# A change to a kernel

A Trainium2 kernel in raw Bass. Each change is traced through the code before it is run; then its result is given, and at the end why.

## The inputs

From the reference program:

~~~python
D_MODEL = 1024
BATCH = 1
SEQ = 256
DEPTH = 1
N_HEADS = 8
HEAD_DIM = 64
ATTN_WIDTH = N_HEADS * HEAD_DIM
ROPE_THETA = 10000.0
MOBA_BLOCK = 256
MOBA_TOPK = 3
Q_CHUNK = 64
SSM_GROUP_SIZE = 16
SSM_GROUPS = 32
SSM_WIDTH = SSM_GROUPS * SSM_GROUP_SIZE
SSM_STATE = 64
DT_MIN = 0.001
DT_MAX = 0.1
IN_WIDTH = SSM_WIDTH + 3 * ATTN_WIDTH + 2 * D_MODEL
N_EXPERTS = 32
TOP_K = 4
D_FF = D_MODEL
SWIGLU_ALPHA = 1.702
SWIGLU_LIMIT = 7.0
MOE_BLOCK = 128
NORM_EPS = 1e-6
NEG_INF = -1e30
DEPTH_2 = 4
N_MIXERS = 3
N_CONV_LAYERS = (DEPTH_2 + 2) // 3
N_POOL_LAYERS = (DEPTH_2 + 1) // 3
N_ATTN_LAYERS = DEPTH_2 // 3
CONV_WIDTH = 3
POOL_WINDOWS = (2, 4, 8, 16)
N_POOL_GROUPS = len(POOL_WINDOWS)
POOL_GROUP_CH = D_MODEL // N_POOL_GROUPS
HEAD_DIM_2 = 128
N_HEADS_2 = D_MODEL // (2 * HEAD_DIM_2)
Q_BLOCK = 128
NUM_BUCKETS = 32
MAX_DISTANCE = 128
D_FF_2 = ((8 * D_MODEL // 3 + 255) // 256) * 256
EPS = 1e-6
_drawn_inputs = setup_inputs
def setup_inputs(seed=0):
    out = dict(first_inputs(seed))
    for name, value in second_inputs(seed + 1).items():
        if name != "x":
            out[name + "_2"] = value
    return out
def setup_inputs(seed=0):
    import zlib
    import numpy as np
    out = dict(_drawn_inputs(seed))
    spreads = {}
    factors = {'ssm_lam_re': 8.0, 'b_gate': 8.0, 'b_up': 8.0, 'b_down': 8.0, 'lambda_k1_2': 8.0}
    for name, (base, spread) in spreads.items():
        noise = np.random.default_rng([zlib.crc32(name.encode()), seed]).standard_normal(out[name].shape)
        drawn = base * np.exp(spread * noise) if base else spread * noise
        out[name] = jnp.asarray(drawn.astype(out[name].dtype))
    for name, factor in factors.items():
        out[name] = (out[name] * factor).astype(out[name].dtype)
    return out
~~~

## The kernel

This version passes the check below. Parts that the changes do not touch are left out, as marked.

~~~python
from contextlib import ExitStack
import numpy as np
import concourse.bass as bass
from concourse import mybir
ALU = mybir.AluOpType
ACT = mybir.ActivationFunctionType
AX_X = mybir.AxisListType.X
F32 = mybir.dt.float32
F32R = mybir.dt.float32r
I32 = mybir.dt.int32
P = 128
T = 256
TT = T // P
D = 1024
KC = D // P
SSM_W = 512
SC = SSM_W // P
GROUPS, STATE, GCH = 32, 64, 16
ST = GROUPS * STATE // P
HEADS, HD = 8, 64
E, TOPK, F = 32, 4, 1024
CAP = 128
HALF = 512
EXTRA = T * TOPK // CAP
# ... lines 25 to 30 stand in the diff
D_FF = 2816
FC2 = D_FF // 256
HEADS2, HD2 = 4, 128
BUCKETS = 32
LAMBDA_INIT = 0.8 - 0.6 * float(np.exp(-0.3 * 2))
POOL_WINDOWS = (2, 4, 8, 16)
PADW = 16
PIECE = 16 * P
SLOTS = 12
PRE_SLOTS = 8
RAW = 6
AHEAD = 4
EXPERT_PIECES = 12
FFN_PIECES = 3 * FC2
PI = float(np.pi)
# ... lines 46 to 64 left out
for _name, _w in (("ident", P), ("ones", P), ("before", P), ("rotate", P), ("causal", P), ("flip", P),
# ... lines 66 to 73 left out
    half, exact = BUCKETS // 2, BUCKETS // 4
# ... lines 75 to 78 left out
def constants():
# ... lines 80 to 84 left out
    put("ident", np.eye(P))
# ... lines 86 to 94 left out
    half = HD // 2
# ... lines 96 to 107 left out
        self.engine, self.sem, self.n, self.before = engine, sem, 0, 0
# ... lines 109 to 112 left out
PRE = [("w_ada", t) for t in range(24)] + [("w_in", t) for t in range(16)] + [("w_attn", 0), ("w_attn", 1), ("w_glu", 0),
       ("w_ssm", 0), ("w_ssm", 1)] + [("w_out", t) for t in range(4)]
N_ADA, N_PRE = 24, len(PRE)
GATE_AT, UP_AT, DOWN_AT = (0, 4), (2, 6), 8
# ... lines 117 to 121 left out
assert FFN_BODY == RAW and EXPERT_PIECES == 2 * RAW and FFN_HEAD + FFN_BODY * FFN_TRIPS == FFN_PIECES - FFN_TAIL
MIXER_H, FFN_H = (0, 0, 3, 5), (1, 2, 4, 6)
def late_fills(n):
    return n // RAW + (n % RAW >= AHEAD)
def shares(n):
    pool = sum(i % EXPERT_PIECES in POOL_PIECES for i in range(n + 1))
    return n + 1 - pool, pool
def build(nc, io):
    with ExitStack() as ctx:
        sems = {}
        def sem(name):
            if name not in sems:
                sems[name] = ctx.enter_context(nc.semaphore(name))
            return sems[name]
# ... lines 136 to 188 left out
        ident, ones = co("ident"), co("ones")
# ... lines 190 to 203 left out
        ff = view(4096, KC, T)
# ... lines 205 to 211 left out
        y_tok = view(12288, D)
        act_e, e_s, e_u, e_g = (view(13312 + n * HALF, HALF) for n in range(4))
        sel_w = view(15616, TT, CAP)
        sel_t = view(15872, T)
# ... lines 216 to 250 left out
        psum = ctx.enter_context(nc.psum_tensor("psum", [P, 8, 512], F32))
        def halves(b, n=1):
            return psum[:, b:b + n, :].rearrange("p a (m t) -> p (a m) t", t=T)
        full = [sem(f"weights_in{s}") for s in range(SLOTS)]
        late_full = [sem(f"late_weights_in{s}") for s in range(SLOTS)]
        pieces = sem("pieces_read")
# ... lines 257 to 263 left out
        def expert_low(engine, block_, n, b):
            block_.wait_ge(high_done, b * EXPERT_PIECES + (n + 1))
            low_part(engine, n).then_inc(pool_low if n % EXPERT_PIECES in POOL_PIECES else low_done, 1)
# ... lines 267 to 271 left out
        def _(sp):
# ... lines 273 to 279 left out
            with sp.Fori(1, N_ADA // PRE_SLOTS) as i:
                for s in range(PRE_SLOTS):
                    sp.wait_ge(pieces, i * PRE_SLOTS + (s + 1 - PRE_SLOTS))
                    sp.dma_start(ring[:, s, :], row("w_ada", i * PRE_SLOTS + s)).then_inc(full[s], 16)
            for n in range(N_ADA, N_PRE):
                name, t = PRE[n]
                sp.wait_ge(pieces, n + 1 - PRE_SLOTS)
                sp.dma_start(ring[:, n % PRE_SLOTS, :], io[name][t]).then_inc(full[n % PRE_SLOTS], 16)
            for n in range(RAW):
                sp.wait_ge(pieces, max(i for i in range(N_PRE) if i % PRE_SLOTS == n) + 1)
                sp.dma_start(ring[:, n, :], io["w_exp"][n]).then_inc(full[n], 16)
            for n in range(RAW, EXPERT_PIECES):
                sp.wait_ge(pieces, N_PRE + n + 1 - RAW)
                sp.dma_start(ring[:, n % RAW, :], io["w_exp"][n]).then_inc(full[n % RAW], 16)
            with sp.Fori(1, E) as e:
                for n in range(EXPERT_PIECES):
                    sp.wait_ge(pieces, e * EXPERT_PIECES + (N_PRE + n + 1 - RAW))
                    sp.dma_start(ring[:, n % RAW, :], row("w_exp", e * EXPERT_PIECES + n)).then_inc(full[n % RAW], 16)
            sp.wait_ge(sem("tables"), 1)
            blocks = sp.value_load(nblk[0:1, 0:1], min_val=E, max_val=E + EXTRA)
            with sp.If(blocks > E):
                with sp.Fori(E, blocks) as b:
                    e = sp.value_load(etab[0:1, bass.ds(b, 1)], min_val=0, max_val=E - 1)
                    for n in range(EXPERT_PIECES):
                        sp.wait_ge(pieces, b * EXPERT_PIECES + (N_PRE + n + 1 - RAW))
                        sp.dma_start(ring[:, n % RAW, :], row("w_exp", e * EXPERT_PIECES + n)).then_inc(full[n % RAW], 16)
            def load_late(n, name, t):
                if n < RAW:
                    sp.wait_ge(pieces, blocks * EXPERT_PIECES + (N_PRE + n + 1 - RAW))
                else:
                    sp.wait_ge(late, n + 1 - RAW)
                sp.dma_start(ring[:, n % RAW, :], io[name][t]).then_inc((full if n < AHEAD else late_full)[n % RAW], 16)
# ... lines 312 to 329 left out
        def _(pe):
            mm = nc.tensor.matmul
            turn = nc.tensor.transpose
# ... lines 333 to 357 left out
            with pe.Fori(0, N_ADA // PRE_SLOTS) as i:
                for s in range(PRE_SLOTS):
# ... lines 360 to 364 left out
                    last.then_inc(pieces, 1)
            def pair(src, ready=None):
# ... lines 367 to 376 left out
                last.then_inc(pieces, 1)
# ... lines 378 to 402 left out
            for half in range(2):
# ... lines 404 to 408 left out
                last.then_inc(pieces, 1)
            at["pair"] += 2
            ssm_in(1)
            for n in range(2 * SC):
# ... lines 413 to 415 left out
                mm(psum[:, 7, 0:T], co("rotate"), src[:, n % SC, :], start=True, stop=True).then_inc(sem("rope_turned"), 1)
            def attend(head):
# ... lines 418 to 421 left out
                for t, n in ((0, P), (1, 2 * P)):
                    out = psum[:, 7, t * P:t * P + n]
                    mm(out, q_a[rows, c, t * P:(t + 1) * P], k_a[rows, c, 0:n], start=t == 0, stop=False,
                       skip_group_check=True)
                    last = mm(out[:, n - P:n], ident, co("causal"), start=False, stop=True, skip_group_check=True)
                last.then_inc(sem("scores_done"), 1)
            def attend_out(head):
                c, half = head // 2, head % 2
                pe.wait_ge(sem("probs_ready"), head + 1)
                for n in range(3):
                    last = turn(psum[:, 7, n * P:(n + 1) * P], probs[:, n * P:(n + 1) * P], ident)
# ... lines 433 to 440 left out
                mm(out, v_a[:, 0, cols], probs_t[:, 0:2 * P], start=True, stop=False, skip_group_check=True)
                mm(out[:, P:2 * P], v_a[:, 1, cols], probs_t[:, 2 * P:3 * P], start=False, stop=True,
# ... lines 443 to 453 left out
            def quad(src, b):
                slot = next_slot()
                for m in range(4):
                    for k in range(SC):
                        last = mm(halves(b, 2)[:, m, :], blocks_of(slot)[:, m * SC + k, :], src[:, k, :],
                                  start=k == 0, stop=k == SC - 1)
                last.then_inc(pieces, 1)
# ... lines 461 to 478 left out
            for t in range(TT):
                for k in range(KC):
                    last = mm(psum[:, 2, t * E:(t + 1) * E], h[:, k, t * P:(t + 1) * P], pa("router_w", KC, E)[:, k, :],
# ... lines 482 to 484 left out
            for t in range(TT):
                for k in range(KC):
                    last = turn(psum[:, 4 + 2 * t + k // 4, (k % 4) * P:(k % 4 + 1) * P], h[:, k, t * P:(t + 1) * P], ident)
            last.then_inc(sem("h_turned"), 1)
            pe.wait_ge(sem("mask_ready"), 1)
            mm(psum[:, 3, 0:E], co("before"), msk[:, 0, :], start=True, stop=True)
            mm(psum[:, 3, E:2 * E], co("before"), msk[:, 1, :], start=True, stop=False)
            mm(psum[:, 3, E:2 * E], ones, msk[:, 0, :], start=False, stop=True)
            mm(psum[:, 3, 2 * E:3 * E], ones, msk[:, 0, :], start=True, stop=False)
            mm(psum[:, 3, 2 * E:3 * E], ones, msk[:, 1, :], start=False, stop=True).then_inc(sem("places_done"), 1)
            mm(psum[0:HEADS2, 0, 0:2 * T - 1], pa("rel_bias")[0:BUCKETS, :], co("bucket")[0:BUCKETS, :],
               start=True, stop=True)
            mm(psum[:, 1, 0:2], ones, lam2[:], start=True, stop=True).then_inc(sem("line_done"), 1)
            def gather():
                for m in range(KC):
                    out = psum[:, 6 + m // 4, (m % 4) * CAP:(m % 4 + 1) * CAP]
                    for t in range(TT):
                        for part in (h_high, h_low):
                            last = mm(out, part[:, t, m * P:(m + 1) * P], sel[:, t, :],
                                      start=t == 0 and part is h_high, stop=t == TT - 1 and part is h_low)
                last.then_inc(sem("gathered"), 1)
            def expert_weights(n, b):
# ... lines 507 to 509 left out
                else:
                    pe.wait_ge(low_done, b * (EXPERT_PIECES - len(POOL_PIECES)) + dve_n)
# ... lines 512 to 514 left out
            def add_bias(bank, at):
                return mm(psum[:, bank, :], picked_e[0:2 * E, :], bias[0:2 * E, at:at + HALF], start=True, stop=False)
            def hidden(which, half, b):
                bank = 2 * half + which
                add_bias(bank, which * F + half * HALF)
                for n in range(2):
                    w = expert_weights((GATE_AT, UP_AT)[which][half] + n, b)
# ... lines 522 to 524 left out
                    last.then_inc(pieces, 1)
            def turn_act(half, bank, b):
                pe.wait_ge(sem("act_ready"), b * 2 + (half + 1))
                for m in range(4):
                    last = turn(psum[:, bank, m * CAP:(m + 1) * CAP], act_e[:, m * P:(m + 1) * P], ident)
                last.then_inc(sem("act_turned"), 1)
            def down(n, b):
                w = expert_weights(DOWN_AT + n, b)
                for k in range(2):
                    for half in range(2):
                        last = product(psum[:, 4 + half, :], two(act_t, 2 * n + k),
# ... lines 536 to 549 stand in the diff
            pe.wait_ge(sem("line_read"), 2)
            blocks = pe.value_load(nblk[0:1, 0:1], min_val=E, max_val=E + EXTRA)
            pe.wait_ge(sem("h_tok_ready"), 4)
            pe.wait_ge(sem("bias_ready"), 1)
# ... lines 554 to 569 stand in the diff
                add_bias(5, 2 * F + HALF).then_inc(sem("bias_used"), 1)
# ... lines 571 to 587 stand in the diff
            norm_sums(0)
            def late_weights(n, more=0):
                if n < AHEAD:
                    dve_n, pool_n = shares(n)
                    if n in POOL_PIECES:
                        pe.wait_ge(pool_low, blocks * len(POOL_PIECES) + pool_n)
                    else:
                        pe.wait_ge(low_done, blocks * (EXPERT_PIECES - len(POOL_PIECES)) + dve_n)
                else:
                    pe.wait_ge(late_low, more + (n + 1 - AHEAD))
# ... lines 598 to 607 left out
            def late_pair(src, reader, ready=None):
                bank = bank_of_pair(reader)
                w = late_weights(at["late"])
                for k in range(KC):
                    if ready is not None:
                        pe.wait_ge(ready[0], ready[1] + k + 1)
                    for m in range(2):
                        last = product(halves(bank)[:, m, :], two(w, m * KC + k), two(src, k),
# ... lines 616 to 618 left out
            def pool_mixer():
                w = late_weights(at["late"])
                for g in range(len(POOL_WINDOWS)):
                    bank = bank_of_pair("pair_out")
                    pe.wait_ge(sem("cacc_low"), KC + 2 * g + 2)
                    for m in range(2):
                        for k in range(2):
                            last = product(halves(bank)[:, m, :], two(w, g * 4 + m * 2 + k), two(cacc2, 2 * g + k),
# ... lines 627 to 631 left out
            def diff_attention(ready):
# ... lines 633 to 647 left out
                def scores(n):
# ... lines 649 to 651 left out
                    for s in range(2):
                        out = halves(4 + n % 2)[:, s, :]
                        mm(out, q2[:, 2 * head + s, t * P:(t + 1) * P], k2[:, 2 * head + s, :], start=True, stop=False)
                        d = (1 - t) * P
                        last = mm(out, co("flip"), hank[:, head, d:d + T], start=False, stop=True)
# ... lines 657 to 659 left out
                for n in range(HEADS2 * TT):
# ... lines 661 to 664 left out
                    for kt in range(TT):
                        last = turn(psum[:, 6, kt * P:(kt + 1) * P], p2b[:, kt * P:(kt + 1) * P], ident)
# ... lines 667 to 670 left out
                    for ec in range(2):
                        out = halves(head % 2)[:, ec, t * P:(t + 1) * P]
                        for kt in range(TT):
                            last = mm(out, v2[:, kt, (2 * head + ec) * P:(2 * head + ec + 1) * P], p2t[:, kt, :],
                                      start=kt == 0, stop=kt == TT - 1)
                    last.then_inc(sem("o2_done"), 1)
                for head in range(HEADS2):
                    pe.wait_ge(sem("o2_ready"), head + 1)
                    for c in range(2):
                        last = mm(halves(2, 2)[:, head, :], ones, squares[:, 2 * head + c, :], start=c == 0, stop=c == 1)
                last.then_inc(sem("o2_sums"), 1)
            def ffn(layer):
                n0 = at["late"]
                it = layer * FC2
                def hidden_pair(n, i, buf, more=0, first=False):
                    for half in range(2):
                        w = late_weights(n + half, more)
                        for k in range(KC):
                            if first and half == 0:
                                pe.wait_ge(sem("late_h_low"), FFN_H[layer] * KC + k + 1)
                            for m in range(2):
                                last = product(halves(4 + 2 * half + buf)[:, m, :], two(w, m * KC + k), two(h2, k),
# ... lines 693 to 741 left out
        def _(act):
# ... lines 743 to 745 left out
            def rstd_of(b, dst=rstd):
# ... lines 747 to 750 left out
                step(go(lnv[:], psum[:, b, 0:T], ACT.Ln, bias=co("eps"), scale=1.0 / D))
                go(dst[:], lnv[:], ACT.Exp, scale=-0.5).then_inc(sem("rstd_ready"), 1)
# ... lines 753 to 764 left out
            go(cond_e[:], pa("c"), ACT.Exp, scale=-1.0).then_inc(sem("cond_exp"), 1)
# ... lines 766 to 782 left out
            def pair_out(dst, piece, fn=ACT.Copy, scale=1.0):
                act.wait_ge(pieces, piece + 1)
                go(dst, halves(at["pair"] % 2), fn, scale=scale).then_inc(sem("pair_read"), 1)
# ... lines 786 to 792 left out
            for t in range(TT):
                act.wait_ge(pieces, n)
                go(v_a[:, t, :], psum[:, t, :], ACT.Copy).then_inc(sem("pair_read"), 1)
            at["pair"] += 2
            def softmax_exp(head):
# ... lines 798 to 800 left out
                for t, m in ((0, P), (1, 2 * P)):
                    last = go(probs[:, t * P:t * P + m], psum[:, 7, t * P:t * P + m], ACT.Exp, bias=sng[:, t:t + 1],
                              scale=HD ** -0.5, accum_out=ssum[:, t:t + 1])
                last.then_inc(sem("exp_ready"), 1)
            def probs_out(head):
# ... lines 806 to 808 left out
                go(probs_t, psum[:, 7, 0:3 * P], ACT.Copy).then_inc(sem("probs_t_ready"), 1)
            for head in range(HEADS):
# ... lines 811 to 814 left out
                if head % 2:
                    act.wait_ge(sem("attn_done"), head + 1)
                    go(y_a[:, head // 2, :], psum[:, 6, 0:T], ACT.Copy).then_inc(sem("attn_read"), 1)
            act.wait_ge(sem("gelu_arg"), 1)
            go(s_wim, s_wre, ACT.Exp, scale=-2.0 * float(np.sqrt(2.0 / np.pi))).then_inc(sem("gelu_exp"), 1)
            act.wait_ge(pieces, n + 3)
            act.wait_ge(sem("gelu_ready"), 1)
            go(s_wre, halves(0, 2), ACT.Exp, scale=-1.0).then_inc(sem("glu_exp"), 1)
# ... lines 823 to 838 left out
            act.wait_ge(sem("h_turned"), 1)
            for t in range(TT):
                for half in range(2):
                    go(h_high[:, t, half * 512:(half + 1) * 512], psum[:, 4 + 2 * t + half, :], ACT.Copy
                       ).then_inc(sem("h_tok_high"), 1)
            act.wait_ge(sem("line_done"), 1)
            go(line[:, 0:2 * T - 1], psum[0:HEADS2, 0, 0:2 * T - 1], ACT.Copy).then_inc(sem("line_read"), 1)
            go(lam_e[:], psum[:, 1, 0:2], ACT.Exp).then_inc(sem("line_read"), 1)
            act.wait_ge(sem("line_read"), 2)
            act.dma_start(line_dram.ap()[:, 0:2 * T - 1], line[:, 0:2 * T - 1]).then_inc(sem("line_out"), 16)
# ... lines 849 to 856 stand in the diff
                   ).then_inc(sem("act_t_high"), 1)
            def gathered_out(b):
                act.wait_ge(sem("gathered"), b + 1)
                go(hg[0], psum[:, 6:8, :].rearrange("p a (m c) -> p (a m) c", c=CAP), ACT.Copy).then_inc(sem("hg_high"), 1)
            def expert_high(n, b):
                s = n % RAW
                act.wait_ge(full[s], b * 32 + 16 * (fills_before[s] + n // RAW + 1))
                act.wait_ge(pieces, b * EXPERT_PIECES + (N_PRE + n + 1 - RAW))
                go(ring_parts[:, RAW + s, :], ring[:, s, :], ACT.Copy).then_inc(high_done, 1)
            act.preload_act_table_set("sigmoid_and_others")
            act.wait_ge(pieces, N_PRE)
            act.wait_ge(sem("phases_read"), 1)
            for n in range(AHEAD):
# ... lines 870 to 894 stand in the diff
            g2 = pa("norm_g2", 4 * LAYERS, KC)
            def late_first(n, i=None):
                if n >= N_LATE:
                    return
                s, arrived, read = n % RAW, 16 * late_fills(n), n + 1 - RAW
                act.wait_ge(late_full[s], arrived if i is None else i * 16 + arrived)
                if n < RAW:
                    act.wait_ge(pieces, blocks * EXPERT_PIECES + (N_PRE + read))
                else:
                    act.wait_ge(late, read if i is None else i * FFN_BODY + read)
                go(ring_parts[:, RAW + s, :], ring[:, s, :], ACT.Copy).then_inc(late_high, 1)
            def next_input(scales):
                at["x"] += 1
                act.wait_ge(sem("norm_sums"), at["norm"])
                for c in range(KC):
                    act.wait_ge(sem("x_ready"), KC * (at["x"] - 1) + c + 1)
                    go(h2[0][:, c, :], x[:, c, :], ACT.Copy, scale=scales[:, c:c + 1]).then_inc(sem("late_h_high"), 1)
                    if c % 2:
                        go(squares[:, c - 1:c + 1, :], x[:, c - 1:c + 1, :], ACT.Square).then_inc(sem("squares_ready"), 1)
            def result_out(i, done, scales=None):
                act.wait_ge(*done)
                act.wait_ge(sem("norm_sums"), at["norm"])
                if scales is None:
                    go(squares[:, 2 * i:2 * i + 2, :], halves(i % 2), ACT.Square).then_inc(sem("squares_ready"), 1)
                    go(mixed[:, 2 * i:2 * i + 2, :], halves(i % 2), ACT.Copy).then_inc(sem("pair_out"), 1)
                    return
                for fn, dst, signal in ((ACT.Square, squares, "squares_ready"), (ACT.Copy, mixed, "pair_out")):
                    for c in (2 * i, 2 * i + 1):
                        last = go(dst[:, c, :], halves(i % 2)[:, c % 2, :], fn, scale=scales[:, c:c + 1])
                    last.then_inc(sem(signal), 1)
            for layer in range(LAYERS):
                n = LAYER_AT[layer]
                if layer in (0, 3):
                    next_input(g2[:, 4 * layer, :])
                    rstd_of(5, rstd_x)
                    for j in range(4):
                        for i in range(3):
                            late_first(n + 3 * j + i + AHEAD)
                        for c in (2 * j, 2 * j + 1):
                            act.wait_ge(sem("conv_ready"), (0 if layer == 0 else KC) + c + 1)
                            go(cacc2[0][:, c, :], cacc[:, c, :], ACT.Copy).then_inc(sem("cacc_high"), 1)
                    for i in range(4):
                        late_first(n + 12 + i + AHEAD)
                        result_out(i, (late, n + 12 + i + 1))
                elif layer == 1:
                    x_squares()
                    rstd_of(5, rstd_x)
                    late_first(n + AHEAD)
                    for g in range(len(POOL_WINDOWS)):
                        act.wait_ge(sem("pool_ready"), g + 1)
                        go(cacc2[0][:, 2 * g:2 * g + 2, :], cacc[:, 2 * g:2 * g + 2, :], ACT.Copy).then_inc(sem("cacc_high"), 2)
# ... lines 946 to 948 left out
                else:
                    x_squares()
                    rstd_of(5, rstd_x)
                    for c in range(KC):
                        act.wait_ge(sem("h_normed"), c + 1)
                        go(h2[0][:, c, :], mixed[:, c, :], ACT.Copy).then_inc(sem("late_h_high"), 1)
                    for i in range(8):
                        late_first(n + i + AHEAD)
                        act.wait_ge(late, n + i + 1)
                        go((q2, k2)[i // 4][:, 2 * (i % 4):2 * (i % 4) + 2, :], halves(i % 2), ACT.Copy,
                           scale=HD2 ** -0.5 if i < 4 else 1.0).then_inc(sem("qk_read"), 1)
                    for i in range(8, 12):
                        late_first(n + i + AHEAD)
                    act.wait_ge(late, n + 12)
                    for t in range(TT):
                        for half in range(2):
                            go(v2[:, t, half * 512:(half + 1) * 512], psum[:, 2 * t + half, :], ACT.Copy
                               ).then_inc(sem("v2_read"), 1)
                    for i in range(HEADS2 * TT):
                        act.wait_ge(sem("max2_ready"), i + 1)
                        for s in range(2):
                            last = go(p2[:, s, :], halves(4 + i % 2)[:, s, :], ACT.Exp, bias=ng2[:, s:s + 1],
# ... lines 971 to 975 left out
                        go(p2t.rearrange("p a b -> p (a b)"), psum[:, 6, 0:2 * P], ACT.Copy).then_inc(sem("p2t_ready"), 1)
                        if i % TT == TT - 1:
                            head = i // TT
                            act.wait_ge(sem("o2_done"), i + 1)
                            step(go(o2[:, 2 * head:2 * head + 2, :], halves(head % 2), ACT.Copy))
# ... lines 981 to 983 left out
                    step(go(o2_ln, halves(2, 2), ACT.Ln, bias=co("eps"), scale=1.0 / (2 * HD2)))
                    go(o2_rstd, o2_ln, ACT.Exp, scale=-0.5).then_inc(sem("o2_rstd_ready"), 1)
                    for c in range(KC):
                        act.wait_ge(sem("o2_normed"), c + 1)
                        go(o2_parts[0][:, c, :], o2[:, c, :], ACT.Copy).then_inc(sem("o2_high"), 1)
                    for i in range(4):
                        late_first(n + 12 + i + AHEAD)
# ... lines 991 to 1007 left out
                def hidden_first(i, buf):
                    act.wait_ge(sem("f_ready"), i)
                    go(f_parts[0][:, buf, :, :], f_a, ACT.Copy).then_inc(sem("f_high"), 1)
# ... lines 1011 to 1033 left out
                for j in range(4):
# ... lines 1035 to 1038 left out
                    go(squares[:, 2 * j:2 * j + 2, :], halves(j), ACT.Square).then_inc(sem("squares_ready"), 1)
                rstd_of(4)
        @block.gpsimd
        def _(pool):
# ... lines 1043 to 1051 left out
            blocks = pool.value_load(nblk[0:1, 0:1], min_val=E, max_val=E + EXTRA)
# ... lines 1053 to 1062 left out
        def _(dve):
# ... lines 1064 to 1066 left out
            def tt(out, a, b, op):
                return v.tensor_tensor(out, a, b, op)
            def ts(out, a, s1, s2, op0, op1=ALU.bypass):
                return v.tensor_scalar(out, a, s1, s2, op0, op1)
            def stt(out, a, s, b, op0, op1):
                return v.scalar_tensor_tensor(out=out, in0=a, scalar=s, in1=b, op0=op0, op1=op1)
# ... lines 1073 to 1147 left out
            dve.wait_ge(pieces, N_ADA)
# ... lines 1149 to 1173 left out
            def to_h(scales, ready, dst=None):
# ... lines 1175 to 1181 left out
                dve.sem_inc(sem("rstd_used"), 1)
# ... lines 1183 to 1227 left out
            def softmax_max(head):
# ... lines 1229 to 1231 left out
                ts(sng, smx, -(HD ** -0.5), None, ALU.mult).then_inc(sem("max_ready"), 1)
            def softmax_norm(head):
# ... lines 1234 to 1236 left out
                ts(probs[:, P:3 * P], probs[:, P:3 * P], srec[:, 1:2], None, ALU.mult).then_inc(sem("probs_ready"), 1)
            def gate(head):
                dve.wait_ge(sem("pair_read"), 8 + head + 1)
                part = gates[:, 2 * head:2 * head + 2, :]
                step(ts(part, part, 1.0, None, ALU.add))
                step(v.reciprocal(part, part))
            for part in range(SC):
# ... lines 1244 to 1252 left out
                stt(y_s[:, part, :], u_s[:, part, :], pa("ssm_d")[:, part:part + 1], psum[:, 6, 0:T], ALU.mult, ALU.add
# ... lines 1254 to 1259 left out
            dve.sem_inc(sem("phases_read"), 1)
            step(tt(s_wre, y_s, y_s, ALU.mult))
            step(ts(s_wre, s_wre, 0.044715, 1.0, ALU.mult, ALU.add))
            tt(s_wre, s_wre, y_s, ALU.mult).then_inc(sem("gelu_arg"), 1)
            for i in range(2):
                dve.wait_ge(pieces, N_ADA + 16 + i + 1)
                tt(h[:, 4 * i:4 * i + 4, :], gates[:, KC + 4 * i:KC + 4 * i + 4, :], halves(2 + 2 * i, 2), ALU.mult
                   ).then_inc(sem("merged"), 1)
                if i == 0:
                    dve.wait_ge(sem("gelu_exp"), 1)
                    step(ts(s_wim, s_wim, 1.0, None, ALU.add))
# ... lines 1271 to 1274 left out
            step(ts(s_wre, s_wre, 1.0, None, ALU.add))
            step(v.reciprocal(s_wre, s_wre))
            tt(y_s, y_s, s_wre, ALU.mult).then_inc(sem("y_s_ready"), 1)
            for i in range(2):
                dve.wait_ge(pieces, N_ADA + 16 + 3 + i + 1)
                dve.wait_ge(sem("merged"), 2 + i)
                step(tt(s_tmp, gates[:, 4 * i:4 * i + 4, :], halves(2 + 2 * i, 2), ALU.mult))
# ... lines 1282 to 1289 left out
            ts(nv1, top[:, :, 0], -1.0, None, ALU.mult).then_inc(sem("top_ready"), 1)
            for t in range(TT):
                fourth = top[:, t, TOPK - 1:TOPK]
                ts(msk[:, t, :], lg[:, t, :], fourth, None, ALU.is_gt)
                step(ts(eqm[:, t, :], lg[:, t, :], fourth, None, ALU.is_equal))
                step(v.tensor_tensor_scan(cum[:, t, :], ones[:, 0:E], eqm[:, t, :], 0.0, ALU.mult, ALU.add))
            step(v.tensor_reduce(need, msk, AX_X, ALU.add))
            step(ts(need, need, -1.0, float(TOPK), ALU.mult, ALU.add))
            for t in range(TT):
                step(stt(eqm[:, t, :], cum[:, t, :], need[:, t:t + 1], eqm[:, t, :], ALU.is_le, ALU.mult))
# ... lines 1300 to 1305 left out
            for t in range(TT):
                last = ts(wts[:, t, :], wts[:, t, :], wrec[:, t:t + 1], None, ALU.mult)
            step(last)
            dve.wait_ge(sem("places_done"), 1)
            step(ts(posm, msk, 1e6, -1e6, ALU.mult, ALU.add))
            step(tt(posm, posm, psum[:, 3, 0:TT * E].rearrange("p (t e) -> p t e", e=E), ALU.add))
            step(v.tensor_copy(cnt, psum[:, 3, 2 * E:3 * E]))
            step(ts(extra, cnt, float(CAP), None, ALU.is_gt))
            for j in range(2, PASSES):
                step(ts(exc, cnt, float(j * CAP), None, ALU.is_gt))
# ... lines 1316 to 1324 left out
            step(ts(cmp_b, cmp_b, 1.0, float(CAP), ALU.add, ALU.mult))
# ... lines 1326 to 1332 left out
            ts(nblk[:], end_[:, E - 1:E], float(E), None, ALU.add).then_inc(sem("tables"), 1)
            dve.wait_ge(sem("tables"), 1)
            dve.wait_ge(sem("line_read"), 2)
            ts(lam[:], lam_e[:, 0:1], lam_e[:, 1:2], LAMBDA_INIT, ALU.subtract, ALU.add)
            blocks = dve.value_load(nblk[0:1, 0:1], min_val=E, max_val=E + EXTRA)
            def expert_of(b):
                return dve.value_load(etab[0:1, bass.ds(b, 1)], min_val=0, max_val=E - 1)
            def select(b, e):
                for t in range(TT):
                    last = ts(sel[:, t, :], co("slot"), basetab[:, bass.ds(b, 1)], posm[:, t, bass.ds(e, 1)],
                              ALU.add, ALU.is_equal)
                last.then_inc(sem("sel_ready"), 1)
            def pick(e):
                v.tensor_copy(picked_e[0:2 * E, :], co("one_hot")[0:2 * E, bass.ds(e, 1)].broadcast_to([2 * E, CAP])
                              ).then_inc(sem("picked_ready"), 1)
            for n in range(4):
                t, half = n // 2, slice(n % 2 * HALF, (n % 2 + 1) * HALF)
                dve.wait_ge(sem("h_tok_high"), n + 1)
                tt(h_low[:, t, half], psum[:, 4 + n, :], h_high[:, t, half], ALU.subtract
                   ).then_inc(sem("h_tok_ready"), 1)
# ... lines 1353 to 1375 stand in the diff
                cols = slice(4 * half, 4 * half + 4)
                tt(act_t[1][:, cols, :], psum[:, bank, :].rearrange("p (m c) -> p m c", c=CAP), act_t[0][:, cols, :],
                   ALU.subtract).then_inc(sem("act_t_low"), 1)
            def gathered_second(b):
                dve.wait_ge(sem("hg_high"), b + 1)
                tt(hg[1], psum[:, 6:8, :].rearrange("p a (m c) -> p (a m) c", c=CAP), hg[0], ALU.subtract
                   ).then_inc(sem("hg_low"), 1)
            def lows(b, *those):
                for n in those:
                    expert_low(v, dve, n, b)
# ... lines 1386 to 1420 stand in the diff
                assert moe.n == MOE_STEPS, moe.n
            add_tokens(blocks)
            dve.wait_ge(sem("scatter_read"), blocks * 4 + 8)
            dve.sem_inc(sem("ff_ready"), KC)
            g2 = pa("norm_g2", 4 * LAYERS, KC)
            at["h"] = at["added"] = 0
            def late_second(n, i=None):
                if n >= N_LATE:
                    return
                dve.wait_ge(late_high, n + 1 - AHEAD if i is None else i * FFN_BODY + (n + 1 - AHEAD))
                low_part(v, n).then_inc(late_low, 1)
            def add_result(src, scales, next_scales=None):
                at["norm"] += 1
                dve.wait_ge(sem("rstd_ready"), at["norm"])
                for n in range(KC + 3):
                    if n < KC:
                        stt(mixed[:, n, :], src[:, n, :], scales[:, n:n + 1], rstd[:], ALU.mult, ALU.mult
# ... lines 1438 to 1443 left out
                    if next_scales is not None and c >= 0:
                        dve.wait_ge(sem("late_h_high"), at["h"] + c + 1)
                        stt(h2[1][:, c, :], x[:, c, :], next_scales[:, c:c + 1], h2[0][:, c, :], ALU.mult, ALU.subtract
# ... lines 1447 to 1455 left out
            result, scales = ff, coef[:, 3, :]
            for layer in range(LAYERS):
                n = LAYER_AT[layer]
                if layer == 1:
# ... lines 1460 to 1463 left out
                    for c in range(KC):
                        last = stt(up[:, c, PADW:PADW + T], x[:, c, :], g2[:, 4 * layer, c:c + 1], rstd_x[:], ALU.mult, ALU.mult)
# ... lines 1466 to 1486 left out
                    late_second(n + AHEAD)
                elif layer == 2:
                    add_result(result, scales)
                    factor()
                    for c in range(KC):
                        stt(mixed[:, c, :], x[:, c, :], g2[:, 4 * layer, c:c + 1], rstd_x[:], ALU.mult, ALU.mult
# ... lines 1493 to 1497 left out
                    for i in range(12):
                        late_second(n + i + AHEAD)
                    for i in range(HEADS2 * TT):
                        dve.wait_ge(sem("scores2_done"), i + 1)
                        step(v.tensor_reduce(mx2, halves(4 + i % 2), AX_X, ALU.max))
                        ts(ng2, mx2, -1.0, None, ALU.mult).then_inc(sem("max2_ready"), 1)
# ... lines 1504 to 1506 left out
                        step(ts(p2a, p2[:, 1, :], rc2[:, 1:2], None, ALU.mult))
                        if i >= 1:
                            dve.wait_ge(sem("p2_turned"), i)
                        stt(p2b, p2[:, 0, :], rc2[:, 0:1], p2a, ALU.mult, ALU.subtract).then_inc(sem("p2_ready"), 1)
                        dve.wait_ge(sem("p2_ready"), i + 1)
                    dve.wait_ge(sem("o2_rstd_ready"), 1)
                    for c in range(KC):
                        stt(o2[:, c, :], o2[:, c, :], subln[:, c % 2:c % 2 + 1], o2_rstd[:, c // 2, :], ALU.mult, ALU.mult
# ... lines 1515 to 1518 left out
                    for i in range(12, 16):
                        late_second(n + i + AHEAD)
# ... lines 1521 to 1560 left out
                def gate_pair(count, i, buf):
                    dve.wait_ge(late, count)
                    tt(f_g, halves(4 + buf), along(rstd_x[:], 2), ALU.mult).then_inc(sem("f_g_ready"), 1)
                def up_pair(count, i, buf):
                    dve.wait_ge(late, count)
                    tt(f_u, halves(6 + buf), along(rstd_x[:], 2), ALU.mult).then_inc(sem("f_u_ready"), 1)
# ... lines 1567 to 1667 left out
        for half in range(2):
# ... lines 1669 to 1703 left out
~~~

## The check

Each version is built for the chip and then run in the instruction-level simulator with its race detector on. The run must end, and the outputs must be finite and agree with the reference within bounds. A version can fail by a data race, a semaphore race, a deadlock, NaN or inf, wrong values, a read of memory that it has not written, or a refusal by the build. The simulator fills memory that was never written with NaN and refuses most reads of bytes that still belong to an earlier tile.

## Change 1, to the kernel above

~~~diff
--- before.py
+++ after.py
@@ -25,6 +25,7 @@
 BLOCKS = E + EXTRA + 1
 PASSES = -(-T // CAP)
 LIMIT, ALPHA = 7.0, 1.702
+SIGMOID_LIMIT = float(1.0 / (1.0 + np.exp(-LIMIT * ALPHA)))
 EPS = 1e-6
 NEG = -1e30
 LAYERS = 4
@@ -536,14 +537,17 @@
                                        two(w, slice((2 * k + half) * HALF, (2 * k + half + 1) * HALF)),
                                        start=False, stop=n == 3 and k == 1)
                 last.then_inc(pieces, 1)
+            def turn_selection(b):
+                pe.wait_ge(sem("sel_w_ready"), b + 1)
+                for t in range(TT):
+                    last = turn(psum[:, 7, t * P:(t + 1) * P], sel_w[:, t, :], ident)
+                last.then_inc(sem("sel_turned"), 1)
             def scatter(b):
                 pe.wait_ge(sem("y_tok_ready"), b + 1)
                 pe.wait_ge(sem("sel_t_ready"), b + 1)
                 for n in range(4):
-                    if n >= 2:
-                        pe.wait_ge(sem("scatter_read"), b * 4 + (4 + n - 1))
                     for m in range(2):
-                        last = mm(halves(n % 2)[:, m, :], y_tok[:, (2 * n + m) * P:(2 * n + m + 1) * P], sel_t,
+                        last = mm(halves(n)[:, m, :], y_tok[:, (2 * n + m) * P:(2 * n + m + 1) * P], sel_t,
                                   start=True, stop=True)
                     last.then_inc(sem("scatter_done"), 1)
             pe.wait_ge(sem("tables"), 1)
@@ -554,16 +558,15 @@
             pe.wait_ge(sem("sel_ready"), 1)
             gather()
             pe.sem_inc(sem("act_turned"), 1)
-            pe.sem_inc(sem("sel_turned"), 1)
             with pe.Fori(0, blocks) as b:
                 pe.wait_ge(sem("hg_low"), b + 1)
                 pe.wait_ge(sem("picked_ready"), b + 1)
                 pe.wait_ge(sem("scatter_read"), b * 4 + 4)
                 hidden(0, 0, b)
                 hidden(1, 0, b)
+                turn_selection(b)
                 hidden(0, 1, b)
                 turn_act(0, 6, b)
-                pe.wait_ge(sem("sel_t_ready"), b + 1)
                 hidden(1, 1, b)
                 pe.wait_ge(sem("y_tok_ready"), b + 1)
                 add_bias(4, 2 * F)
@@ -571,17 +574,15 @@
                 pe.wait_ge(sem("act_t_low"), b * 2 + 1)
                 down(0, b)
                 down(1, b)
-                scatter(b)
+                turn_act(1, 2, b)
+                pe.wait_ge(sem("sel_t_ready"), b + 1)
                 pe.wait_ge(sem("sel_ready"), b + 2)
                 gather()
-                turn_act(1, 2, b)
-                pe.wait_ge(sem("sel_w_ready"), b + 1)
-                for t in range(TT):
-                    last = turn(psum[:, 3, t * P:(t + 1) * P], sel_w[:, t, :], ident)
-                last.then_inc(sem("sel_turned"), 1)
                 pe.wait_ge(sem("act_t_low"), b * 2 + 2)
+                scatter(b)
                 down(2, b)
                 down(3, b)
+            turn_selection(blocks)
             pe.wait_ge(sem("scatter_read"), blocks * 4 + 4)
             scatter(blocks)
             pe.wait_ge(sem("scatter_read"), blocks * 4 + 8)
@@ -849,8 +850,8 @@
             act.wait_ge(sem("tables"), 1)
             blocks = act.value_load(nblk[0:1, 0:1], min_val=E, max_val=E + EXTRA)
             def gate_sigmoid(half, b):
-                act.wait_ge(sem("e_g_ready"), b * 2 + (half + 1))
-                go(e_s, e_g, ACT.Sigmoid, scale=ALPHA).then_inc(sem("e_s_ready"), 1)
+                act.wait_ge(pieces, b * EXPERT_PIECES + (N_PRE + GATE_AT[half] + 2))
+                go(e_s, psum[:, 2 * half, :], ACT.Sigmoid, scale=ALPHA).then_inc(sem("e_s_ready"), 1)
             def act_out(half, bank, b):
                 act.wait_ge(sem("act_turned"), b * 2 + (half + 2))
                 go(act_t[0][:, 4 * half:4 * half + 4, :], psum[:, bank, :].rearrange("p (m c) -> p m c", c=CAP), ACT.Copy
@@ -870,25 +871,28 @@
                 expert_high(n, 0)
             gathered_out(0)
             with act.Fori(0, blocks) as b:
-                expert_high(AHEAD, b)
-                expert_high(AHEAD + 1, b)
+                expert_high(4, b)
                 gate_sigmoid(0, b)
-                for n in range(AHEAD + 2, AHEAD + 6):
+                expert_high(5, b)
+                expert_high(6, b)
+                act.wait_ge(sem("sel_turned"), b + 1)
+                go(sel_t, psum[:, 7, 0:T], ACT.Copy).then_inc(sem("sel_t_ready"), 1)
+                expert_high(7, b)
+                expert_high(8, b)
+                act.wait_ge(sem("act_ready"), b * 2 + 1)
+                gate_sigmoid(1, b)
+                expert_high(9, b)
+                act_out(0, 6, b)
+                for n in range(10, 14):
                     expert_high(n, b)
-                act_out(0, 6, b)
-                gate_sigmoid(1, b)
-                expert_high(AHEAD + 6, b)
-                expert_high(AHEAD + 7, b)
-                expert_high(AHEAD + 8, b)
-                expert_high(AHEAD + 9, b)
+                act_out(1, 2, b)
                 gathered_out(b + 1)
-                act_out(1, 2, b)
-                act.wait_ge(sem("sel_turned"), b + 2)
-                go(sel_t, psum[:, 3, 0:T], ACT.Copy).then_inc(sem("sel_t_ready"), 1)
-                expert_high(AHEAD + 10, b)
-                expert_high(AHEAD + 11, b)
+                expert_high(14, b)
+                expert_high(15, b)
                 act.wait_ge(pieces, b * EXPERT_PIECES + (N_PRE + EXPERT_PIECES))
                 go(y_tok.rearrange("p (a n) -> p a n", a=2), psum[:, 4:6, :], ACT.Copy).then_inc(sem("y_tok_ready"), 1)
+            act.wait_ge(sem("sel_turned"), blocks + 1)
+            go(sel_t, psum[:, 7, 0:T], ACT.Copy).then_inc(sem("sel_t_ready"), 1)
             act.preload_act_table_set("natural_log_exp_and_others")
             squares_of(ff, (sem("ff_ready"), 0))
             rstd_of(0)
@@ -1353,23 +1357,22 @@
             e = expert_of(0)
             select(0, e)
             pick(e)
-            v.memset(sel_t, 0.0).then_inc(sem("sel_t_ready"), 1)
+            v.memset(sel_w, 0.0).then_inc(sem("sel_w_ready"), 1)
             dve.wait_ge(sem("bias_ready"), 1)
             v.memset(y_tok, 0.0).then_inc(sem("y_tok_ready"), 1)
             v.memset(ff, 0.0).then_inc(sem("scatter_read"), 4)
             dve.wait_ge(sem("scatter_read"), 4)
             moe = Chain(dve, sem("dve_expert_steps"))
-            MOE_STEPS = 4
+            MOE_STEPS = 6
             def gate_out(half, b):
-                dve.wait_ge(pieces, b * EXPERT_PIECES + (N_PRE + GATE_AT[half] + 2))
-                ts(e_g, psum[:, 2 * half, :], LIMIT, None, ALU.min).then_inc(sem("e_g_ready"), 1)
+                dve.wait_ge(sem("e_s_ready"), b * 2 + (half + 1))
+                moe(ts(e_g, psum[:, 2 * half, :], LIMIT, None, ALU.min))
+                moe(stt(e_g, e_s, SIGMOID_LIMIT, e_g, ALU.min, ALU.mult))
             def activate(half, b):
                 dve.wait_ge(pieces, b * EXPERT_PIECES + (N_PRE + UP_AT[half] + 2))
                 moe(ts(e_u, psum[:, 2 * half + 1, :], LIMIT, -LIMIT, ALU.min, ALU.max))
-                dve.wait_ge(sem("e_s_ready"), b * 2 + (half + 1))
-                moe(stt(e_u, e_u, 1.0, e_g, ALU.add, ALU.mult))
                 dve.wait_ge(sem("act_turned"), b * 2 + (half + 1))
-                tt(act_e, e_u, e_s, ALU.mult).then_inc(sem("act_ready"), 1)
+                stt(act_e, e_u, 1.0, e_g, ALU.add, ALU.mult).then_inc(sem("act_ready"), 1)
                 dve.wait_ge(sem("act_ready"), b * 2 + (half + 1))
             def act_second(half, bank, b):
                 dve.wait_ge(sem("act_t_high"), b * 2 + (half + 1))
@@ -1386,35 +1389,33 @@
             def add_tokens(b):
                 for n in range(4):
                     dve.wait_ge(sem("scatter_done"), b * 4 + (n + 1))
-                    tt(ff[:, 2 * n:2 * n + 2, :], ff[:, 2 * n:2 * n + 2, :], halves(n % 2), ALU.add
+                    tt(ff[:, 2 * n:2 * n + 2, :], ff[:, 2 * n:2 * n + 2, :], halves(n), ALU.add
                        ).then_inc(sem("scatter_read"), 1)
             lows(0, 0, 2, 3)
             gathered_second(0)
             with dve.Fori(0, blocks) as b:
                 moe.before = b * MOE_STEPS
                 e, e_next = expert_of(b), expert_of(b + 1)
-                lows(b, 5)
                 gate_out(0, b)
-                lows(b, 6)
+                lows(b, 5, 6)
                 activate(0, b)
                 lows(b, 8)
+                gate_out(1, b)
+                act_second(0, 6, b)
+                lows(b, 9)
                 dve.wait_ge(sem("sel_turned"), b + 1)
                 dve.wait_ge(sem("sel_ready"), b + 1)
                 for t in range(TT):
                     last = ts(sel_w[:, t, :], sel[:, t, :], wts[:, t, bass.ds(e, 1)], None, ALU.mult)
                 last.then_inc(sem("sel_w_ready"), 1)
-                dve.wait_ge(sem("sel_w_ready"), b + 1)
+                dve.wait_ge(sem("sel_w_ready"), b + 2)
                 dve.wait_ge(sem("gathered"), b + 1)
                 select(b + 1, e_next)
-                lows(b, 9)
-                act_second(0, 6, b)
-                gate_out(1, b)
-                lows(b, 11)
                 activate(1, b)
-                lows(b, 12)
+                lows(b, 11, 12)
+                act_second(1, 2, b)
+                gathered_second(b + 1)
                 add_tokens(b)
-                gathered_second(b + 1)
-                act_second(1, 2, b)
                 dve.wait_ge(sem("bias_used"), b + 1)
                 pick(e_next)
                 lows(b, 14, 15)
~~~

### Trace

1. Inventory.
   - Constants: `SIGMOID_LIMIT` is added.
   - PE helpers: `turn_selection(b)` transposes `sel_w` into bank 7. `scatter` uses `halves(n)`, banks 0 to 3, and drops its inner `scatter_read` wait.
   - PE loop: the seed increment of `sel_turned` goes. The selection turn moves after `hidden(1,0)`, `turn_act(1,2)` moves before `gather`, and `scatter(b)` moves after it. A tail `turn_selection(blocks)` is added.
   - ACT: the sigmoid reads PSUM bank 0 or 2 on `pieces`. The loop is reordered, and `sel_t` comes from bank 7, with a tail copy.
   - DVE: the zero memset moves from `sel_t` to `sel_w`. `gate_out`, `activate`, `MOE_STEPS` and the loop order change. `add_tokens` reads `halves(n)`.

2. Arithmetic. The old form took the sigmoid of min(g, 7). The new form takes sigmoid(ALPHA*g), then `stt(e_g, e_s, SIGMOID_LIMIT, e_g, ALU.min, ALU.mult)`. Sigmoid is increasing, so min(sigmoid(ALPHA*g), sigmoid(ALPHA*7)) is the same value. `act_e` becomes (e_u+1)*e_g, the same product. The chain holds 2 steps per `gate_out` and 1 per `activate`, so 2*2+2*1 = 6, equal to `MOE_STEPS`. Each stt has two SBUF tensors and an immediate, and ScalarE may read PSUM.

3. Do ACT and DVE collide on bank 0 or 2? ACT reads after `pieces` reaches 12b+N_PRE+2 (half 0) or +6 (half 1). DVE waits for `e_s_ready` 2b+half+1 before reading. `turn_act(1,2)` overwrites bank 2 only after `act_ready` 2b+2, which follows DVE's gate read. These accesses are ordered.

4. Is `e_s` overwritten early? Before `gate_sigmoid(1,b)` ACT waits `act_ready` 2b+1, after DVE's half 0 use. Before the next block's half 0 it has passed `act_out(1,2,b)`, whose `act_turned` 2b+3 follows `act_ready` 2b+2. That is covered.

5. Is the selection paired with the right tokens?
   - b=0: `sel_w_ready` is 1 from the memset, the turn sets `sel_turned` 1, ACT sets `sel_t_ready` 1, and `y_tok` is zero. DVE then writes block 0's weights, giving `sel_w_ready` 2.
   - b=5: the turn waits for 6 and takes block 4's weights; `y_tok_ready` 6 is block 4's output.
   - Tail: both stand at blocks+1 and hold the last block.
   DVE waits `sel_turned` b+1 before replacing `sel_w`. ACT replaces `sel_t` after that count too, behind `scatter(b-1)` in PE order, and the Trainium skill's TensorE page has matmuls complete in program order. The pairing holds.

6. `scatter(b)` on banks 0 to 3: banks 0 and 1 were read before `act_ready` 2b+1, bank 3 before 2b+2, and bank 2 carried the turned activations, whose last reader signals `act_t_low` 2b+2, waited just ahead. The next block's `hidden(0,0)` waits `scatter_read` 4(b+1)+4 = 4b+8, all four adds of block b. The removed inner wait guarded only the reuse of two banks, and four are used now.

7. Deadlock, block b.
   - ACT: highs 4, 5, 6 are produced before its `sel_turned` wait, while PE needs only weights 0 to 3 for that.
   - DVE: lows 5, 6 need `high_done` 12b+7, already given. `act_ready` 2b+1 needs `pieces` 4 of the block and `act_turned` 2b+1; the seed gives 1 at b=0.
   - PE pieces 4 to 7 need highs up to 7, and `expert_high(13)` needs 8 pieces read, which `hidden(1,1)` supplies.
   - `turn_act(1)` needs down pieces 8 and 9 and `act_ready` 2b+2. `select` has already given `sel_ready` b+2 for `gather`.
   - Highs 14, 15 need 9 and 10 pieces, given by downs 0 and 1. No cycle appears on the printed lines.

8. Banks 6 and 7 inside the loop. `turn_selection(b)` writes bank 7, which held gathered tokens; PE waited `hg_low` b+1 at the top, after both ACT's and DVE's reads. `gather` rewrites bank 7 after `sel_t_ready` b+1 and bank 6 after `act_t_low` 2b+1. Every reader is covered there.

9. Bank 7 after the loop. The last trip, b=blocks-1, issues `gather()` into banks 6 and 7. ACT's `gathered_out(blocks)` and DVE's `gathered_second(blocks)` read `psum[:, 6:8, :]`. PE continues with `act_t_low` 2*blocks, `scatter`, `down(2)`, `down(3)`, then `turn_selection(blocks)`, writing `psum[:, 7, ...]`. What holds that write behind the two reads?
   - Its own wait is `sel_w_ready` blocks+1, signalled before DVE's `activate(1, b)`, far ahead of `gathered_second`.
   - `act_t_low` 2*blocks comes from `act_second(1,2)`, which precedes `gathered_second(b+1)`; the matching `act_out(1,2)` precedes `gathered_out(b+1)`.
   - `scatter` waits `y_tok_ready` blocks and `sel_t_ready` blocks, both earlier.
   - `down(3)` waits the block's eighth DVE low part, number 11, done in `lows(b, 11, 12)` before `act_second`. Piece 10, the pool share, hangs on high 10, also earlier.
   - The loop's `hg_low` wait would ask for blocks+1, but no further trip runs it.
   - `scatter_read` blocks*4+4 would cover both reads, since DVE runs `gathered_second` before `add_tokens(b)`, but that wait stands after the turn.
   So nothing orders the write against either read. The PE work between may delay it, which is not an order. The overwritten tokens are never used, so values survive; the accesses still conflict. The Trainium skill's PSUM page says two engines on one bank and quadrant at once is a collision error, reads included.

10. Tail remainder. ACT's final `sel_t` copy waits `sel_turned` blocks+1, and `scatter(blocks)` waits `sel_t_ready` blocks+1. Both hold. Other users of the `sel_w` bytes before the memset are in left-out lines, and no verdict rests on them.

11. Weighing: arithmetic, pairing and progress hold. The one fault is the tail `turn_selection(blocks)` writing bank 7 with no wait for the last gather's readers on ACT and DVE. It exists on every run whatever `blocks` is, so the race detector is expected to report a data race. The remaining doubt is whether the timing of scatter and two downs hides it.

Verdict before the run: it fails with a data race (chance of passing: 10 in 100).

### Result

The version failed with a data race.

~~~text
PsumBankConflict: PSUM bank conflict (core 0): PE WRITE(psum) and the earlier DVE READ(psum) both use PSUM bank 7, partitions 0-31, and nothing orders them: the earlier instruction is DVE instruction #1310 and engine PE is only synchronized with DVE instructions through #1309.
Prior Instruction I-10557 : DVE TensorTensor wait:S[hg_high]>=R[DVE_tmp_10516] out=[dt.float32r@h_parts_set:[[2048, 128], [1, 1024]]] in=[dt.float32@psum_set+3072:[[4096, 128], [1, 1024]], dt.float32r@arena_parts_set+10240:[[17300, 128], [1, 1024]]] op=AluOpType.subtract  update:S[hg_low]++1
Current Instruction I-2300 :  PE Matmult wait:S[sel_w_ready]>=R[PE_tmp_2297] out=[dt.float32@psum_set+3584:[[4096, 128], [1, 128]]] in=[dt.float32@con_set:[[1481, 128], [1, 128]], dt.float32@arena_set+15616:[[17300, 128], [1, 128]]] start_tensor_calc=True stop_tensor_calc=True is_transpose=True tile_size=(128, 128) tile_position=(0, 0) 
~~~

## Trying a fix

Step 9 found it. PE's I-2300, waiting on `sel_w_ready`, is the tail `turn_selection(blocks)`, since 3584 is 7 × 512; DVE's I-10557, #1310, is `gathered_second(blocks)`. PE knows DVE only through #1309. The existing `scatter_read` wait must precede the turn.

~~~diff
--- before.py
+++ after.py
@@ -583,6 +583,6 @@
                 down(2, b)
                 down(3, b)
+            pe.wait_ge(sem("scatter_read"), blocks * 4 + 4)
             turn_selection(blocks)
-            pe.wait_ge(sem("scatter_read"), blocks * 4 + 4)
             scatter(blocks)
             pe.wait_ge(sem("scatter_read"), blocks * 4 + 8)
~~~

Count `blocks * 4 + 4` is the memset's 4 plus the loop's adds. The last adds follow `gathered_second(blocks)`, which waits for ACT's `hg_high`, so both readers are covered. Those adds need only the loop's scatters, already issued, so no cycle forms. No count or tile changes. What remains is a fault after the tail that the stop hid, perhaps in left-out lines; that risk is modest. Chance of passing: 88 in 100.

The patched version passed the check.

The run confirms the cure and that no printed or left-out later line fails; it was not run on a chip. It orders more than bank 7 needs: the tail turn, and ACT's copy behind it, can no longer overlap the last adds. "must precede the turn" is false: `hg_low` at blocks+1 suffices. "need only the loop's scatters" is false too: in DVE order the last adds also follow `gathered_second(blocks)`, hence `hg_high`. That chain starts at the last trip's `gather()`, which PE issues before the moved wait, so the conclusion that no cycle forms still holds.

## Why change 1 failed

The rule comes from the check and from the Trainium skill's PSUM page: a TensorE write and a VectorE or ScalarE read of one bank and quadrant must be ordered, whether or not the values are used again. Inside the loop, `pe.wait_ge(sem("hg_low"), b + 1)` guards this write. Before the change the turn used bank 3, and the printed tail wrote no bank 7 before its `scatter_read` wait. On a chip an overlap raises `PSUM_COLLISION` and status 1004; whether the timing overlaps there was not run.

The trace in hindsight. The verdict was right, and step 9 decided it: it named the tail turn, both readers of the last gather, and the `scatter_read` wait that would cover them but stood too late.

Step 11's doubt, whether timing hides the fault, is settled for the checker: order counts, not delay. On the printed lines the ACT read that step 9 also named is unordered too, though no message shows it; the patched version covers it through `hg_high`. Step 9's remark on piece 10 being the pool share infers `POOL_PIECES`, which is left out; the finding does not need it. Step 10 left earlier users of the `sel_w` bytes open; the patched version passed with the same memset and shows no fault there.

To carry over. When a helper that writes a PSUM bank is also called once after a loop, list the waits anywhere in the loop that protected that bank, and check that each reader or writer that the last trip leaves on the bank is ordered before the tail call, by the same wait with the count of the trip that never runs or by any other signal that covers it.
